# A change to a kernel

A Trainium2 kernel in raw Bass. Each change is traced through the code before it is run; then its result is given, and at the end why.

## The inputs

From the reference program:

~~~python
D_MODEL = 1024
BATCH = 1
SEQ = 1024
DEPTH = 1
MIX_WIDTH = D_MODEL
ATTN_HEAD_DIM = 64
ATTN_WIDTH = MIX_WIDTH // 2
ATTN_HEADS = ATTN_WIDTH // ATTN_HEAD_DIM
ATTN_KV_HEADS = ATTN_HEADS // 4
ATTN_KV_WIDTH = ATTN_KV_HEADS * ATTN_HEAD_DIM
WINDOW = 128
ATTN_BLOCK = 128
HGRN_KEY_DIM = 128
HGRN_WIDTH = MIX_WIDTH - ATTN_WIDTH
HGRN_HEADS = HGRN_WIDTH // HGRN_KEY_DIM
HGRN_VAL_DIM = HGRN_WIDTH // HGRN_HEADS
HGRN_KEY_WIDTH = HGRN_HEADS * HGRN_KEY_DIM
CHUNK = 64
IN_SPLITS = (ATTN_WIDTH, ATTN_KV_WIDTH, ATTN_KV_WIDTH, HGRN_KEY_WIDTH, HGRN_KEY_WIDTH, HGRN_WIDTH, HGRN_WIDTH)
IN_COLS = sum(IN_SPLITS)
IN_OFFSETS = tuple(int(s) for s in np.cumsum(IN_SPLITS)[:-1])
D_FF = ((8 * D_MODEL) // 3 + 255) // 256 * 256
CONV_WIDTH = 3
N_MOD = 6
EPS = 1e-6
POOL_WIDTH = D_MODEL // 2
POOL_WINDOWS = (2, 4, 8, 16)
N_POOL_GROUPS = len(POOL_WINDOWS)
POOL_GROUP_DIM = POOL_WIDTH // N_POOL_GROUPS
DIFF_HEAD_DIM = 64
N_DIFF_HEADS = D_MODEL // (4 * DIFF_HEAD_DIM)
def setup_inputs(seed=0):
    out = dict(first_inputs(seed))
    for name, value in second_inputs(seed + 1).items():
        if name != "x":
            out[name + "_2"] = value
    return out
def setup_inputs(seed=0):
    import zlib
    import numpy as np
    out = dict(_drawn_inputs(seed))
    spreads = {}
    factors = {'mix_norm_g': 3.098,
     'attn_sinks': 64.0,
     'attn_out_g': 9.968,
     'hgrn_lb_logits': 6.619,
     'hgrn_out_g': 5.482,
     'ffn_norm_g': 3.048,
     'conv_b': 8.0,
     'lam_q1_2': 5.934,
     'lam_k1_2': 5.034,
     'lam_q2_2': 64.0,
     'lam_k2_2': 64.0}
    for name, (base, spread) in spreads.items():
        noise = np.random.default_rng([zlib.crc32(name.encode()), seed]).standard_normal(out[name].shape)
        drawn = base * np.exp(spread * noise) if base else spread * noise
        out[name] = jnp.asarray(drawn.astype(out[name].dtype))
    for name, factor in factors.items():
        out[name] = (out[name] * factor).astype(out[name].dtype)
    return out
~~~

## The kernel

This version passes the check below. Parts that the changes do not touch are left out, as marked.

~~~python
import numpy as np
import concourse.bass as bass
from concourse import mybir
from concourse.alu_op_type import AluOpType as ALU
F32 = mybir.dt.float32
F32R = mybir.dt.float32r
U32 = mybir.dt.uint32
ACT = mybir.ActivationFunctionType
AX = mybir.AxisListType
P = 128
D = 1024
T = 1024
KD = D // P
NB = T // P
HALF = 512
FF = 2816
FT = FF // P
FG = FT // 2
EPS = 1e-6
HEADS = 4
DH = 64
WINDOWS = (2, 4, 8, 16)
LEVELS = 7
NEG = -1e30
FAR = 1e32
F_TINY = 2.0 ** -63
LAMBDA_INIT = 0.2
T_F, T_Q, T_I, T_G, T_QA, T_KA, T_VA = 0, 4, 8, 12, 16, 20, 21
IN_TILES = 22
M_SHIFT, M_SCALE, M_GATE, M_SHIFT_F, M_SCALE_F, M_GATE_F = (8 * n for n in range(6))
ADA_CHUNK = 512
ADA_FIRST = 4
ADA_REST = 8
COLS = {}
# ... lines 35 to 40 left out
NCOLS = _n
C_IDENT, C_AMASK, C_LMASK, C_DIST = 0, 128, 384, 384 + LEVELS * 64
C_CNT = C_DIST + T
C_SLOPE = C_CNT + 4 * 16
NCONST = C_SLOPE + 4
U_IN, U_OUT = 0, IN_TILES
U_FFN1 = U_OUT + KD
U_POOL = U_FFN1 + 6 * FG
U_GATE_A = U_POOL + 4
U_BR_A = U_GATE_A + KD
U_QKV = U_BR_A + 4
U_GATE_B = U_QKV + 12
U_BR_B = U_GATE_B + KD
U_OUT2 = U_BR_B + 4
U_FFN2 = U_OUT2 + KD
UNITS = U_FFN2 + 6 * FG
UPTO = {1: U_OUT, 2: U_OUT, 3: U_OUT, 4: U_FFN1, 5: U_POOL, 6: U_QKV, 7: U_GATE_B, 8: U_FFN2}
def build(nc, wstream, x_t, ada, cols_d, const_d, sinks_d, lams_d, pool_mix, x_spill, out, upto=99):
    base = 16512
    K = 1024
    def at(name, shape, dtype, offset):
        return nc.alloc_sbuf_tensor_at(name, shape, dtype, offset=base + offset)
    raw = [at(f"raw{s}", [P, 1024], F32, 4 * K * s) for s in range(2)]
    w_hi = [at(f"w_hi{s}", [P, 1024], F32R, 8 * K + 4 * K * s) for s in range(2)]
    w_lo = [at(f"w_lo{s}", [P, 1024], F32R, 16 * K + 4 * K * s) for s in range(2)]
    o = 24 * K
    def small(name, n):
        nonlocal o
        t = at(name, [P, n], F32, o)
        o += -(-4 * n // 32) * 32
        return t
# ... lines 72 to 78 left out
    mod = small("mod", 48)
# ... lines 80 to 110 left out
    h_hi = at("h_hi", [P, KD, T], F32R, A0)
    h_lo = at("h_lo", [P, KD, T], F32R, A0 + 32 * K)
# ... lines 113 to 115 left out
    xw = at("xw", [P, 26, T], F32, XW0)
    x = xw[:, 0:KD, :]
    W0 = XW0 + 32 * K
    def wk(name, shape, dtype, kib):
        return at(name, shape, dtype, W0 + int(kib * K))
# ... lines 121 to 123 left out
    sq = [wk(f"sq{s}", [P, T], F32, 64 + 4 * s) for s in range(2)]
    sq_sum = wk("sq_sum", [P, T], F32, 0)
# ... lines 126 to 129 left out
    act_hi = wk("act_hi", [P, 2, T], F32R, 44)
    act_lo = wk("act_lo", [P, 2, T], F32R, 52)
# ... lines 132 to 137 left out
    gated = wk("gated", [P, KD, T], F32, 32)
# ... lines 139 to 148 left out
    post_t = [wk(f"post_t{s}", [P, T], F32, 8 + 4 * s) for s in range(2)]
    mix_t = [wk(f"mix_t{s}", [P, T], F32, 64 + 4 * s) for s in range(2)]
    ps = [nc.alloc_psum_tensor(f"ps{s}", [P, T], F32) for s in range(4)]
    ident = const[:, C_IDENT:C_IDENT + P]
    def col(name, n=0, w=1):
        return cols[:, COLS[name][0] + n:COLS[name][0] + n + w]
    def colv(name):
        return cols[:, COLS[name][0]:COLS[name][0] + COLS[name][1]].rearrange("p (n a) -> p n a", a=1)
    def half(t, h):
        return t[:, h * HALF:(h + 1) * HALF]
    def sem(name):
        return nc.alloc_semaphore(name)
    class Chain:
        def __init__(self, eng, s):
            self.eng, self.s, self.base, self.n, self.i, self.per = eng, s, 0, 0, None, 0
        def value(self):
            return self.base + self.n if self.i is None else self.i * self.per + (self.base + self.n)
        def step(self, ins):
            ins.then_inc(self.s, 1)
            self.n += 1
        def wait(self, back=0):
            self.eng.wait_ge(self.s, self.value() - back if back else self.value())
        def enter(self, i, per):
            self.base, self.n, self.i, self.per = self.base + self.n, 0, i, per
        def leave(self, trips):
            assert self.n == self.per, (self.n, self.per)
            self.base, self.n, self.i = self.base + self.per * trips, 0, None
    raw_ready = [sem(f"raw_ready{s}") for s in range(2)]
    w_split = sem("w_split")
    unit_done = sem("unit_done")
# ... lines 179 to 182 left out
    ada_rest_ready, ada_rest_acc, ada_rest_sum, mod_rest = (sem("ada_rest_ready"), sem("ada_rest_acc"),
                                                            sem("ada_rest_sum"), sem("mod_rest"))
    sq_ready, sq_added, stat_ready, rms_ready, rinv_ready, rb_ready = (
        sem("sq_ready"), sem("sq_added"), sem("stat_ready"), sem("rms_ready"), sem("rinv_ready"), sem("rb_ready"))
    nrm_scaled, nrm_hi, h_ready = sem("nrm_scaled"), sem("nrm_hi"), sem("h_ready")
# ... lines 188 to 199 left out
    mixed_hi, mixed_ready = sem("mixed_hi"), sem("mixed_ready")
    x_back = sem("x_back")
    out_free = sem("out_free")
    ffn = [{n: sem(f"ffn{b}_{n}") for n in ("conv0", "conv", "silu", "act", "hi", "act_ready", "dn_full",
                                            "dn_free")} for b in (1, 2)]
    fin_x = sem("fin_x")
    spilled = sem("spilled")
    pl_free, pl_w, pl_pooled, pl_mixed, pl_hi, pl_ready = (
        sem(n) for n in ("pl_free", "pl_w", "pl_pooled", "pl_mixed", "pl_hi", "pl_ready"))
# ... lines 209 to 215 left out
    gb_free, bb_full, bb_free, mx_hi, mx_ready = (
        sem(n) for n in ("gb_free", "bb_full", "bb_free", "mx_hi", "mx_ready"))
    o2_free, x_back2, post_scaled, post_added = (
        sem(n) for n in ("o2_free", "x_back2", "post_scaled", "post_added"))
# ... lines 220 to 227 left out
    def _(sp):
        def load_unit(u, s, first=False):
            if not first:
                sp.wait_ge(w_split, 2 * u - 2)
            sp.dma_start(raw[s][:, :], wstream[u, :, :]).then_inc(raw_ready[s], 16)
        def load_ada(j, first=False):
            if not first:
                sp.wait_ge(ada_rest_acc, j)
            sp.dma_start(ada_rest[:, :, :], ada[ADA_FIRST + j, :, :, :]).then_inc(ada_rest_ready, 16)
        sp.dma_start(cols[:, :], cols_d).then_inc(cols_ready, 16)
        sp.dma_start(x, x_t).then_inc(x_ready, 16)
        for s in range(2):
            load_unit(s, s, first=True)
        sp.wait_ge(h_ready, KD)
        load_ada(0, first=True)
        with sp.Fori(1, ADA_REST) as i:
            for s in range(2):
                load_unit(2 * i + s, s)
            load_ada(i)
        with sp.Fori(ADA_REST, UPTO.get(upto, UNITS) // 2) as i:
            for s in range(2):
                load_unit(2 * i + s, s)
    @block.gpsimd
    def _(pool):
        pool.memset(ones[:, :], 1.0).then_inc(ones_ready, 1)
        pool.memset(eps[:, :], EPS).then_inc(eps_ready, 1)
        pool.wait_ge(ones_ready, 1)
        def split(u, s, i, first=False):
            pool.wait_ge(raw_ready[s], 16 * i + 16)
            if not first:
                pool.wait_ge(unit_done, u - 1)
            pool.tensor_tensor(w_hi[s][:, :], raw[s][:, :], ones[:, :].broadcast_to([P, 1024]),
                               ALU.mult).then_inc(w_split, 1)
            pool.wait_ge(w_split, 2 * u + 1)
            pool.tensor_tensor(w_lo[s][:, :], raw[s][:, :], w_hi[s][:, :].bitcast(F32),
                               ALU.subtract).then_inc(w_split, 1)
        for s in range(2):
            split(s, s, 0, first=True)
        with pool.Fori(1, UPTO.get(upto, UNITS) // 2) as i:
            for s in range(2):
                split(2 * i + s, s, i)
    @block.tensor
    def _(pe):
        def unit_tile(ps_out, s, nk, off, hi, lo, first_k=0, start=True, stop=True, count_last=False):
            for k in range(nk):
                wsl = slice(off + k * P, off + (k + 1) * P)
                a, z = start and k == 0, stop and k == nk - 1
                for h in range(2):
                    sl = slice(h * HALF, (h + 1) * HALF)
                    mm = pe.matmul(ps_out[:, sl], w_hi[s][:, wsl], hi[:, first_k + k, sl], start=a, stop=False)
                    if count_last and k == 0 and h == 0:
                        mm.then_inc(unit_done, 1)
                    pe.matmul(ps_out[:, sl], w_hi[s][:, wsl], lo[:, first_k + k, sl], start=False, stop=False)
                for h in range(2):
                    sl = slice(h * HALF, (h + 1) * HALF)
                    mm = pe.matmul(ps_out[:, sl], w_lo[s][:, wsl], hi[:, first_k + k, sl], start=False, stop=z)
            return mm
        def gemm_pair(i, u0, hi, lo, free):
            for s in range(2):
                pe.wait_ge(w_split, 2 * (2 * i + (u0 + s)) + 2)
                pe.wait_ge(free, 2 * i + (s + 1))
                unit_tile(ps[s], s, KD, 0, hi, lo).then_inc(unit_done, 1)
        def gemm(units, u0, hi, lo, free):
            with pe.Fori(0, units // 2) as i:
                gemm_pair(i, u0, hi, lo, free)
        def branch(u0, hi, lo, full, free):
            with pe.Fori(0, 2) as i:
                for s in range(2):
                    pe.wait_ge(w_split, 2 * (2 * i + (u0 + s)) + 2)
                    for n in range(2):
                        pe.wait_ge(free, 4 * i + (2 * s + n + 1))
                        unit_tile(ps[n], s, 4, n * 4 * P, hi, lo).then_inc(unit_done if n else full, 1)
        def norm(n, count_last=False):
            pe.wait_ge(sq_added, KD * (n + 1))
            for j in range(NB):
                mm = pe.matmul(ps[3][:, j:j + 1], sq_sum[:, j * P:(j + 1) * P], ones[:, :], start=True, stop=True)
                if count_last and j == 0:
                    mm.then_inc(unit_done, 1)
            mm.then_inc(stat_ready, 1)
            pe.wait_ge(rinv_ready, n + 1)
            for j in range(NB):
                mm = pe.matmul(ps[2][:, j * P:(j + 1) * P], rinv[:, j:j + 1].broadcast_to([P, P]), ident,
                               start=True, stop=True)
            mm.then_inc(rb_ready, 1)
        def transposes(dst, src, n=NB):
            for j in range(n):
                mm = pe.transpose(dst[:, j * P:(j + 1) * P], src[:, j * P:(j + 1) * P], ident)
            return mm
        pe.wait_ge(ones_ready, 1)
        pe.wait_ge(ada_first_acc, 1)
        for j in range(16):
            mm = pe.matmul(ps[3][:, 16 + j:17 + j], ada_acc4[:, j // 4, (j % 4) * P:(j % 4 + 1) * P], ones[:, :],
                           start=True, stop=True)
        mm.then_inc(ada_first_sum, 1)
        pe.wait_ge(const_ready, 16)
        norm(0)
        pe.wait_ge(h_ready, KD)
        pe.wait_ge(mod_first, 1)
        with pe.Fori(0, ADA_REST) as i:
            gemm_pair(i, U_IN, h_hi, h_lo, in_free)
            pe.wait_ge(ada_rest_acc, i + 1)
            for j in range(4):
                mm = pe.matmul(ps[3][:, j:j + 1], ada_acc[:, j * P:(j + 1) * P], ones[:, :], start=True, stop=True)
            mm.then_inc(ada_rest_sum, 1)
        with pe.Fori(ADA_REST, IN_TILES // 2) as i:
            gemm_pair(i, U_IN, h_hi, h_lo, in_free)
        if upto < 2:
            return
        pe.wait_ge(in_free, IN_TILES + 2)
        pe.wait_ge(mod_rest, ADA_REST)
        k_f, b_c, d_s, p_s = hb[:, 0, :], hb[:, 1, :], (hb[:, 2, :], hb[:, 3, :]), (hb[:, 4, :], hb[:, 5, :])
        k_e, k_tok, q_e, v_tok, s_t, state, v_stage = (hb[:, n, :] for n in (6, 7, 8, 9, 10, 11, 13))
# ... lines 340 to 389 left out
        def window(n, first=False):
# ... lines 391 to 423 left out
        window(0, first=True)
# ... lines 425 to 428 left out
        for g in range(HEADS):
            pe.wait_ge(at_out, g - 1) if g >= 2 else None
            for n in range(NB):
                mm = pe.transpose(ps[g % 2][:, n * P:(n + 1) * P], at_oall[:, n, g, :], ident)
            mm.then_inc(at_ot, 1)
        if upto < 4:
            return
        pe.wait_ge(mixed_ready, KD)
        gemm(KD, U_OUT, h_hi, h_lo, out_free)
        norm(1)
        if upto < 5:
            return
        def ffn_phase(f, u0, hready):
            pe.wait_ge(h_ready, hready)
            def up(t, k, unit, late=False):
                pe.wait_ge(w_split, 2 * unit + 2)
                unit_tile(ps[2 * t + k], k, KD, 0, h_hi, h_lo, count_last=late).then_inc(unit_done, 1)
            def down(i, unit):
                pe.wait_ge(f["act_ready"], 2 * i)
                pe.wait_ge(w_split, 2 * unit + 4)
                for n in range(KD):
                    if n >= 2:
                        pe.wait_ge(f["dn_free"], 8 * i + (n - 9))
                    for s in range(2):
                        mm = unit_tile(ps[2 + n % 2], s, 1, n * P, act_hi, act_lo, first_k=s,
                                       start=(s == 0), stop=(s == 1))
                        if n == KD - 1 and s == 0:
                            mm.then_inc(unit_done, 1)
                    mm.then_inc(f["dn_full"], 1)
            for t in range(2):
                for k in range(2):
                    up(t, k, u0 + 2 * t + k)
            with pe.Fori(1, FG) as i:
                pe.wait_ge(f["act"], 2 * i - 1)
                for k in range(2):
                    up(0, k, 6 * i + (u0 + k - 2))
                down(i, 6 * i + u0)
                for k in range(2):
                    pe.wait_ge(f["dn_free"], 8 * i + (k - 1))
                    up(1, k, 6 * i + (u0 + 2 + k), late=(k == 0))
            down(FG, u0 + 6 * FG - 2)
        ffn_phase(ffn[0], U_FFN1, 2 * KD)
        norm(2, count_last=True)
        norm(3)
        if upto < 6:
            return
        pe.wait_ge(h_ready, 3 * KD)
        gemm(4, U_POOL, h_hi, h_lo, pl_free)
        pe.wait_ge(pl_w, 16)
        for g in range(4):
            pe.wait_ge(pl_pooled, g + 1)
            pe.wait_ge(pl_ready, g - 1) if g >= 2 else None
            for h in range(2):
                mm = pe.matmul(half(ps[2 + g % 2], h), pool_w[:, g, :], half(pool_d, h), start=True, stop=True)
# ... lines 483 to 490 left out
        for t in range(4):
            pe.wait_ge(vd_ready, t - 1) if t >= 2 else None
            transposes(ps[t % 2], vt[:, t, :]).then_inc(vd_t, 1)
        pe.wait_ge(vd_ready, 4)
# ... lines 495 to 520 left out
        if upto < 8:
            return
        pe.wait_ge(df_out, HEADS)
        gemm(KD, U_GATE_B, h_hi, h_lo, gb_free)
        pe.wait_ge(do_ready, 4)
        branch(U_BR_B, do_hi, do_lo, bb_full, bb_free)
        pe.wait_ge(mx_ready, KD)
        gemm(KD, U_OUT2, h_hi, h_lo, o2_free)
        norm(4)
        norm(5)
        if upto < 9:
            return
        ffn_phase(ffn[1], U_FFN2, 4 * KD)
        norm(6)
    @block.scalar
    def _(act):
        chain = Chain(act, act_chain)
        def norm(n, src, ready, ntiles=KD):
            for k in range(KD):
                ready(k)
                if k >= 2:
                    act.wait_ge(sq_added, KD * n + k - 1)
                act.activation(sq[k % 2][:, :], src[:, k, :], ACT.Square).then_inc(sq_ready, 1)
            act.wait_ge(stat_ready, n + 1)
            act.activation(rms[:, :], ps[3][:, 0:NB], ACT.Sqrt, bias=eps[:, :], scale=1.0 / D).then_inc(rms_ready, 1)
        def norm_split(m, shift=None):
            for k in range(KD):
                act.wait_ge(nrm_scaled, KD * m + k + 1)
                act.activation(h_hi[:, k, :], sq[k % 2][:, :], ACT.Identity,
                               bias=(mod[:, shift + k:shift + k + 1] if shift is not None else 0.0)).then_inc(nrm_hi, 1)
        for j in range(ADA_FIRST):
            act.dma_start(ada_first[:, j, :, :], ada[j, :, :, :]).then_inc(ada_first_ready[j], 16)
# ... lines 553 to 560 left out
        act.wait_ge(eps_ready, 1)
        norm(0, x, lambda k: act.wait_ge(x_ready, 16))
        act.wait_ge(mod_first, 1)
        norm_split(0, M_SHIFT)
# ... lines 565 to 611 left out
        def window(n, first=False):
            lo = P if first else 0
            for j in range(2):
                act.wait_ge(at_m, 2 * n + (j + 1))
                for g in range(HEADS):
                    part = at_p[j][:, g * 256 + lo:(g + 1) * 256]
                    act.activation(part, part, ACT.Exp, bias=at_neg[:, 4 * j + g:4 * j + g + 1],
                                   accum_out=at_sum[:, 4 * j + g:4 * j + g + 1])
                act.activation(at_es[:, 4 * j:4 * j + 4], at_es[:, 4 * j:4 * j + 4], ACT.Exp).then_inc(at_e, 1)
                act.wait_ge(at_t, 2 * n + (j + 1))
                act.activation(p_t[j][:, 4 * lo:], ps[2][:, 4 * lo:], ACT.Copy).then_inc(at_pt, 1)
        window(0, first=True)
# ... lines 624 to 627 left out
        for g in range(HEADS):
            act.wait_ge(at_ot, g + 1)
            act.activation(xw[:, T_QA + g, :], ps[g % 2][:, :], ACT.Copy, scale=col("attn_g", g)).then_inc(at_out, 1)
        if upto < 4:
            return
# ... lines 633 to 635 left out
        for k in range(KD):
            act.activation(h_hi[:, k, :], xw[:, T_G + k, :], ACT.Copy).then_inc(mixed_hi, 1)
        norm(1, x, lambda k: act.wait_ge(out_free, 2 + k + 1))
        norm_split(1, M_SHIFT_F)
        if upto < 5:
            return
        def ffn_phase(f, conv, u0):
            def tile(i, t, tail=False):
                act.wait_ge(unit_done, u0 + 2 * t + 1 if tail else 6 * i + (u0 + 4 * t - 1))
                if conv:
                    act.wait_ge(cols_ready, 16)
                    act.activation(conv_u[:, :], ps[2 * t][:, :], ACT.Identity, scale=colv("cw2")[:, 2 * i + t, :],
                                   bias=colv("cb")[:, 2 * i + t, :]).then_inc(f["conv0"], 1)
                    act.wait_ge(f["conv"], 2 * i + (t + 1))
                    act.activation(silu_u[:, :], conv_u[:, :], ACT.Silu).then_inc(f["silu"], 1)
                else:
                    act.activation(silu_u[:, :], ps[2 * t][:, :], ACT.Silu).then_inc(f["silu"], 1)
                act.wait_ge(f["act"], 2 * i + (t + 1))
                if not tail:
                    act.wait_ge(f["dn_full"], 8 * i)
                act.activation(act_hi[:, t, :], act_f[:, :], ACT.Copy).then_inc(f["hi"], 1)
            for t in range(2):
                tile(0, t, tail=True)
            with act.Fori(1, FG) as i:
                for t in range(2):
                    tile(i, t)
        ffn_phase(ffn[0], True, U_FFN1)
        norm(2, x, lambda k: act.wait_ge(ffn[0]["dn_free"], 8 * (FG - 1) + k + 1))
        norm(3, x, lambda k: act.wait_ge(fin_x, k + 1))
        norm_split(2)
        if upto < 6:
# ... lines 667 to 670 left out
        with act.Fori(0, 2) as i:
            for s in range(2):
                act.wait_ge(unit_done, 2 * i + (U_POOL + s + 1))
                act.wait_ge(h_ready, 3 * KD)
                act.activation(pool_p[:, 2 * i + s, :], ps[s][:, :], ACT.Copy).then_inc(pl_free, 1)
        for g in range(4):
            act.wait_ge(pl_mixed, g + 1)
            act.activation(br_hi[:, g, :], ps[2 + g % 2][:, :], ACT.Copy, scale=col("pool_scale", g)).then_inc(pl_hi, 1)
        act.sem_inc(ga_free, 2)
        with act.Fori(0, KD // 2) as i:
            for s in range(2):
                act.wait_ge(unit_done, 2 * i + (U_GATE_A + s + 1))
                act.wait_ge(pl_pooled, 4)
                act.activation(gated[:, 2 * i + s, :], ps[s][:, :], ACT.Sigmoid).then_inc(ga_free, 1)
        if upto < 7:
            return
        act.wait_ge(ba_free, KD + 2)
        act.sem_inc(qkv_free, 2)
        for base_t, sc, dst in ((0, DH ** -0.5, xw[:, 0:4, :]), (4, 1.0, xw[:, 4:8, :]), (8, 1.0, vt)):
# ... lines 690 to 698 left out
        with act.Fori(0, HEADS) as h:
            act.activation(df_k[:, :], xw[:, 4 + h, :], ACT.Copy)
            act.activation(df_q[:, 0, :], xw[:, h, 0:P], ACT.Copy).then_inc(df_qs, 1)
            for i in range(NB):
# ... lines 703 to 708 left out
                if i + 1 < NB:
                    act.activation(df_q[:, (i + 1) % 2, :], xw[:, h, (i + 1) * P:(i + 2) * P], ACT.Copy).then_inc(df_qs, 1)
                act.wait_ge(df_t, NB * h + (i + 1))
                act.activation(df_at[:, 0:i + 1, :], ps[2][:, 0:nk].rearrange("p (n f) -> p n f", f=P),
                               ACT.Copy).then_inc(df_atr, 1)
                act.wait_ge(df_pv, NB * h + (i + 1))
                act.activation(df_o[:, i, :], ps[3][:, 0:P], ACT.Copy, scale=df_rec[:, 0:1]).then_inc(df_oc, 1)
            act.wait_ge(df_sq, h + 1)
            act.activation(df_rms[:, :], df_ssq[:, :], ACT.Sqrt, bias=eps[:, :], scale=1.0 / P).then_inc(df_root, 1)
            act.wait_ge(lam_exp, 2)
            act.wait_ge(df_ot, h + 1)
            act.activation(xw[:, h, :], ps[2][:, :], ACT.Copy, scale=subln8[:, :]).then_inc(df_out, 1)
        if upto < 8:
            return
        act.wait_ge(df_out, HEADS)
        for t in range(4):
            act.activation(do_hi[:, t, :], xw[:, t, :], ACT.Copy).then_inc(do_hi_ready, 1)
        act.sem_inc(gb_free, 2)
        with act.Fori(0, KD // 2) as i:
            for s in range(2):
                act.wait_ge(unit_done, 2 * i + (U_GATE_B + s + 1))
                act.wait_ge(do_ready, 4)
                act.activation(xw[:, 2 * i + s, :], ps[s][:, :], ACT.Sigmoid).then_inc(gb_free, 1)
        for n in range(KD):
            act.wait_ge(bb_free, 2 + n + 1)
            act.activation(h_hi[:, n, :], gated[:, n, :], ACT.Copy).then_inc(mx_hi, 1)
        act.wait_ge(bb_free, KD + 2)
        act.dma_start(x, x_spill).then_inc(x_back2, 16)
        act.sem_inc(o2_free, 2)
        with act.Fori(0, KD // 2) as i:
            for s in range(2):
                act.wait_ge(unit_done, 2 * i + (U_OUT2 + s + 1))
                act.wait_ge(mx_ready, KD)
                act.activation(gated[:, 2 * i + s, :], ps[s][:, :], ACT.Copy).then_inc(o2_free, 1)
        norm(4, gated, lambda k: act.wait_ge(o2_free, 2 + k + 1))
        norm(5, x, lambda k: act.wait_ge(post_added, k + 1))
        norm_split(3)
        if upto < 9:
            return
        ffn_phase(ffn[1], False, U_FFN2)
        norm(6, y_acc, lambda k: act.wait_ge(ffn[1]["dn_free"], 8 * (FG - 1) + k + 1))
        for k in range(KD):
            act.wait_ge(post_added, KD + k + 1)
            act.dma_start(out[:, k, :], x[:, k, :]).then_inc(stored, 16)
        act.wait_ge(stored, 16 * KD)
    @block.vector
    def _(dve):
        chain = Chain(dve, dve_chain)
        def norm(n):
            for k in range(KD):
                dve.wait_ge(sq_ready, KD * n + k + 1)
                if k == 0:
                    dve.tensor_copy(sq_sum[:, :], sq[0][:, :]).then_inc(sq_added, 1)
                else:
                    dve.wait_ge(sq_added, KD * n + k)
                    dve.tensor_tensor(sq_sum[:, :], sq_sum[:, :], sq[k % 2][:, :], ALU.add).then_inc(sq_added, 1)
            dve.wait_ge(rms_ready, n + 1)
            dve.reciprocal(rinv[:, :], rms[:, :]).then_inc(rinv_ready, 1)
            dve.wait_ge(rb_ready, n + 1)
        def norm_split(m, src, gain, shift=None):
            def low(k):
                dve.wait_ge(nrm_hi, KD * m + k + 1)
                if shift is None:
                    ins = dve.tensor_tensor(h_lo[:, k, :], sq[k % 2][:, :], h_hi[:, k, :].bitcast(F32), ALU.subtract)
                else:
                    ins = dve.scalar_tensor_tensor(h_lo[:, k, :], sq[k % 2][:, :], mod[:, shift + k:shift + k + 1],
                                                   h_hi[:, k, :].bitcast(F32), ALU.add, ALU.subtract)
                ins.then_inc(h_ready, 1)
            for k in range(KD):
                if k >= 2:
                    low(k - 2)
                    dve.wait_ge(h_ready, KD * m + k - 1)
                dve.scalar_tensor_tensor(sq[k % 2][:, :], src[:, k, :], gain(k), ps[2][:, :], ALU.mult,
                                         ALU.mult).then_inc(nrm_scaled, 1)
            low(KD - 2)
            low(KD - 1)
# ... lines 785 to 796 left out
        chain.step(dve.tensor_scalar(neg_lam[:, :], neg_lam[:, :], -LAMBDA_INIT, None, ALU.add))
        def ada_sum(dst, src, inc=None):
            w = ADA_CHUNK // 2
            for k in range(KD):
# ... lines 801 to 815 left out
            ada_sum(ada_acc4[:, j, :], ada_first[:, j, :, :], ada_first_acc if j == ADA_FIRST - 1 else None)
        dve.wait_ge(ada_first_sum, 1)
        chain.step(dve.tensor_tensor(mod[:, 0:16], ps[3][:, 16:32], col("ada_b", 0, 16), ALU.add))
        chain.wait()
        dve.scalar_tensor_tensor(gain_m[:, :], mod[:, M_SCALE:M_SCALE + 8], 1.0, col("mix_g", 0, 8), ALU.add,
                                 ALU.mult).then_inc(mod_first, 1)
        norm(0)
        dve.wait_ge(mod_first, 1)
        norm_split(0, x, lambda k: gain_m[:, k:k + 1], M_SHIFT)
        mod_v = mod[:, 16:48].rearrange("p (j n) -> p j n", n=4)
        ada_b_v = col("ada_b", 16, 32).rearrange("p (j n) -> p j n", n=4)
        with dve.Fori(0, ADA_REST) as j:
            chain.enter(j, 2 * KD - 1)
# ... lines 829 to 832 left out
            dve.tensor_tensor(mod_v[:, j, :], ps[3][:, 0:4], ada_b_v[:, j, :], ALU.add).then_inc(mod_rest, 1)
        dve.wait_ge(mod_rest, ADA_REST)
        dve.scalar_tensor_tensor(gain_f[:, :], mod[:, M_SCALE_F:M_SCALE_F + 8], 1.0, col("ffn_g", 0, 8), ALU.add,
                                 ALU.mult).then_inc(mod_rest, 1)
# ... lines 837 to 839 left out
        k_e, q_e, s_t, state, resets = (hb[:, n, :] for n in (6, 8, 10, 11, 12))
        dve.wait_ge(in_free, IN_TILES + 2)
        chain.step(dve.memset(resets, 1.0))
        chain.step(dve.memset(s_t, 0.0))
# ... lines 844 to 856 left out
        def copy_scores(h, lv):
            dve.wait_ge(const_ready, 16)
            dve.wait_ge(hg_s, 8 * h + (lv + 1))
            if lv:
                dve.wait_ge(hg_cp, 8 * h + lv)
            m = P >> (lv + 1)
            dst = s_t.rearrange("p (c b a m) -> p c b a m", c=NB, a=2, m=m)[:, :, :, 1, :]
            msk = lmask[:, lv, :].rearrange("p (a b m) -> p a b m", a=1, m=m).broadcast_to([P, NB, P // (2 * m), m])
            dat = ps[3][:, (lv % 2) * HALF:(lv % 2 + 1) * HALF].rearrange("p (c b m) -> p c b m", c=NB, m=m)
            dve.copy_predicated(dst, msk, dat).then_inc(hg_cp, 1)
# ... lines 867 to 874 left out
            def diffs(lv):
                m = P >> (lv + 1)
                dst = d_s[(lv + 1) % 2].rearrange("p (b a m) -> p b a m", a=2, m=m)
                b4 = b_c.rearrange("p (b a m) -> p b a m", a=2, m=m)
                mid = b4[:, :, 0, m - 1:m].broadcast_to([P, T // (2 * m), m])
                dve.tensor_tensor(dst[:, :, 0, :], mid, b4[:, :, 0, :], ALU.subtract)
                dve.tensor_tensor(dst[:, :, 1, :], b4[:, :, 1, :], mid, ALU.subtract).then_inc(hg_d, 1)
# ... lines 882 to 926 left out
        def hg_gate(h):
            dve.wait_ge(hg_ot, h + 1)
            dve.scalar_tensor_tensor(xw[:, T_G + h, :], ps[h % 2][:, :], col("hgrn_g", h), xw[:, T_G + h, :], ALU.mult,
                                     ALU.mult).then_inc(hg_done, 1)
# ... lines 931 to 948 left out
        WIN = 10
        def window(n, first=False):
# ... lines 951 to 980 left out
        window(0, first=True)
# ... lines 982 to 998 left out
        for k in range(KD):
            dve.wait_ge(mixed_hi, k + 1)
            dve.tensor_tensor(h_lo[:, k, :], xw[:, T_G + k, :], h_hi[:, k, :].bitcast(F32),
                              ALU.subtract).then_inc(mixed_ready, 1)
        dve.wait_ge(mod_rest, ADA_REST + 1)
        dve.wait_ge(x_back, 16)
        gate_m = mod[:, M_GATE:M_GATE + 8].rearrange("p (n a) -> p n a", a=1)
        gate_f = mod[:, M_GATE_F:M_GATE_F + 8]
        dve.sem_inc(out_free, 2)
        with dve.Fori(0, KD // 2) as i:
            for s in range(2):
                dve.wait_ge(unit_done, 2 * i + (U_OUT + s + 1))
                dve.scalar_tensor_tensor(xw[:, 2 * i + s, :], ps[s][:, :], gate_m[:, 2 * i + s, :], xw[:, 2 * i + s, :],
                                         ALU.mult, ALU.add).then_inc(out_free, 1)
        norm(1)
        norm_split(1, x, lambda k: gain_f[:, k:k + 1], M_SHIFT_F)
        if upto < 5:
            return
        def ffn_phase(f, conv, u0, residual):
            def product(i, t, first=False):
                u, v = ps[2 * t], ps[2 * t + 1]
                if conv:
                    dve.wait_ge(f["conv0"], 2 * i + (t + 1))
                    chain.step(dve.scalar_tensor_tensor(conv_u[:, 1:], u[:, 0:T - 1], colv("cw1")[:, 2 * i + t, :],
                                                        conv_u[:, 1:], ALU.mult, ALU.add))
                    chain.wait()
                    dve.scalar_tensor_tensor(conv_u[:, 2:], u[:, 0:T - 2], colv("cw0")[:, 2 * i + t, :],
                                             conv_u[:, 2:], ALU.mult, ALU.add).then_inc(f["conv"], 1)
                dve.wait_ge(f["silu"], 2 * i + (t + 1))
                dve.wait_ge(unit_done, u0 + 2 * t + 2 if first else 6 * i + (u0 + 4 * t))
                if not (first and t == 0):
                    dve.wait_ge(f["act_ready"], 2 * i + t)
                dve.tensor_tensor(act_f[:, :], silu_u[:, :], v[:, :], ALU.mult).then_inc(f["act"], 1)
            def low(i, t):
                dve.wait_ge(f["hi"], 2 * i + (t + 1))
                dve.tensor_tensor(act_lo[:, t, :], act_f[:, :], act_hi[:, t, :].bitcast(F32),
                                  ALU.subtract).then_inc(f["act_ready"], 1)
            def down(i):
                for n in range(KD):
                    dve.wait_ge(f["dn_full"], 8 * i + (n - 7))
                    residual(n, ps[2 + n % 2]).then_inc(f["dn_free"], 1)
            per = 2 if conv else 0
            for t in range(2):
                product(0, t, first=True)
                low(0, t)
            with dve.Fori(1, FG) as i:
                chain.enter(i - 1, per)
                product(i, 0)
                down(i)
                low(i, 0)
                product(i, 1)
                low(i, 1)
                chain.leave(FG - 1)
            down(FG)
        ffn_phase(ffn[0], True, U_FFN1,
                  lambda n, acc: dve.scalar_tensor_tensor(x[:, n, :], acc[:, :], gate_f[:, n:n + 1], x[:, n, :],
                                                          ALU.mult, ALU.add))
        norm(2)
        for k in range(KD):
            dve.scalar_tensor_tensor(x[:, k, :], x[:, k, :], col("final_g", k), ps[2][:, :], ALU.mult,
                                     ALU.mult).then_inc(fin_x, 1)
        norm(3)
        dve.wait_ge(fin_x, KD)
        norm_split(2, x, lambda k: col("pre_g", k))
        if upto < 6:
            return
        dve.wait_ge(pl_free, 2 + 4)
        for g, w in enumerate(WINDOWS):
            p = pool_p[:, g, :]
# ... lines 1068 to 1155 left out
        def mixed_low(n):
            dve.wait_ge(mx_hi, n + 1)
            dve.tensor_tensor(h_lo[:, n, :], gated[:, n, :], h_hi[:, n, :].bitcast(F32),
                              ALU.subtract).then_inc(mx_ready, 1)
        for n in range(KD):
            if n % 2:
                dve.wait_ge(unit_done, U_BR_B + n // 2 + 1)
            else:
                dve.wait_ge(bb_full, n // 2 + 1)
            chain.step(dve.tensor_tensor(mix_t[n % 2][:, :], ps[n % 2][:, :], xw[:, n, :], ALU.mult))
            chain.wait()
            dve.tensor_tensor(gated[:, n, :], gated[:, n, :], mix_t[n % 2][:, :], ALU.add).then_inc(bb_free, 1)
            if n:
                mixed_low(n - 1)
        mixed_low(KD - 1)
        def post(m, y, gain, tmp):
            for k in range(KD):
                if k >= 2:
                    dve.wait_ge(post_added, KD * m + k - 1)
                dve.scalar_tensor_tensor(tmp[k % 2][:, :], y[:, k, :], col(gain, k), ps[2][:, :], ALU.mult,
                                         ALU.mult).then_inc(post_scaled, 1)
                if k:
                    dve.wait_ge(post_scaled, KD * m + k)
                    dve.tensor_tensor(x[:, k - 1, :], x[:, k - 1, :], tmp[(k - 1) % 2][:, :],
                                      ALU.add).then_inc(post_added, 1)
            dve.wait_ge(post_scaled, KD * m + KD)
            dve.tensor_tensor(x[:, KD - 1, :], x[:, KD - 1, :], tmp[(KD - 1) % 2][:, :], ALU.add).then_inc(post_added, 1)
        norm(4)
        dve.wait_ge(x_back2, 16)
        post(0, gated, "post_g", post_t)
        norm(5)
        norm_split(3, x, lambda k: col("fpre_g", k))
        if upto < 9:
            return
        dve.memset(y_acc[:, :, :], 0.0).then_inc(y_zero, 1)
        dve.wait_ge(y_zero, 1)
        ffn_phase(ffn[1], False, U_FFN2,
                  lambda n, acc: dve.tensor_tensor(y_acc[:, n, :], y_acc[:, n, :], acc[:, :], ALU.add))
        norm(6)
        post(1, y_acc, "fpost_g", sq)
    block_cm.__exit__(None, None, None)
def constants():
    t = np.zeros((P, NCONST), np.float32)
# ... lines 1199 to 1204 left out
        second = r[(r // m) % 2 == 1]
# ... lines 1206 to 1213 left out
def columns(v):
    return np.ascontiguousarray(np.asarray(v, np.float32).reshape(-1, P).T)
def up_units(w):
    k, n = w.shape
    return w.reshape(k // P, P, n // P, P).transpose(2, 1, 0, 3).reshape(n // P, P, k)
def branch_units(w):
    u = up_units(w)
    return u.reshape(KD // 2, 2, P, HALF).transpose(0, 2, 1, 3).reshape(KD // 2, P, D)
def ffn_units(first, second, down):
    a, b, d = up_units(first), up_units(second), down.reshape(FT, P, D)
    order = [a[0], b[0], a[1], b[1]]
    for i in range(1, FG):
        order += [a[2 * i], b[2 * i], d[2 * i - 2], d[2 * i - 1], a[2 * i + 1], b[2 * i + 1]]
    return np.stack(order + [d[FT - 2], d[FT - 1]])
def kernel(**inputs):
    import concourse.bacc as bacc
# ... lines 1230 to 1264 left out
    args = {k: nc.dram_tensor(k, a.shape, mybir.dt.from_np(a.dtype), kind="ExternalInput").ap()
            for k, a in arrays.items()}
    args["x_spill"] = nc.dram_tensor("x_spill", (P, KD, T), F32, kind="Internal").ap()
    args["out"] = nc.dram_tensor("out", (P, KD, T), F32, kind="ExternalOutput").ap()
# ... lines 1269 to 1273 left out
~~~

## The check

Each version is built for the chip and then run in the instruction-level simulator with its race detector on. The run must end, and the outputs must be finite and agree with the reference within bounds. A version can fail by a data race, a semaphore race, a deadlock, NaN or inf, wrong values, a read of memory that it has not written, or a refusal by the build. The simulator fills memory that was never written with NaN and refuses most reads of bytes that still belong to an earlier tile. The race detector takes semaphore waits and drains, with what follows from them, as order. Queue order serves between TensorE's matmuls and transposes, except in the row-tile case below; on another engine it does not order a compute instruction's write after an earlier compute instruction's read, whatever the distance. It also counts as data races, when nothing orders them, two engines on one PSUM bank and 32-partition quadrant, reads included; two matmuls from different row tiles of one tiling mode into one bank and quadrant; and two Pool instructions in which different Q7 cores both read or both write the same 16 partitions, the cores being counted from each operand's start partition. A wait on an engine's compute instruction covers its earlier compute instructions. Most reads of SBUF or PSUM bytes last written under another tensor's name are refused, padding included.

## Change 1, to the kernel above

~~~diff
--- before.py
+++ after.py
@@ -268,15 +268,13 @@
                 split(2 * i + s, s, i)
     @block.tensor
     def _(pe):
-        def unit_tile(ps_out, s, nk, off, hi, lo, first_k=0, start=True, stop=True, count_last=False):
+        def unit_tile(ps_out, s, nk, off, hi, lo, first_k=0, start=True, stop=True):
             for k in range(nk):
                 wsl = slice(off + k * P, off + (k + 1) * P)
                 a, z = start and k == 0, stop and k == nk - 1
                 for h in range(2):
                     sl = slice(h * HALF, (h + 1) * HALF)
-                    mm = pe.matmul(ps_out[:, sl], w_hi[s][:, wsl], hi[:, first_k + k, sl], start=a, stop=False)
-                    if count_last and k == 0 and h == 0:
-                        mm.then_inc(unit_done, 1)
+                    pe.matmul(ps_out[:, sl], w_hi[s][:, wsl], hi[:, first_k + k, sl], start=a, stop=False)
                     pe.matmul(ps_out[:, sl], w_hi[s][:, wsl], lo[:, first_k + k, sl], start=False, stop=False)
                 for h in range(2):
                     sl = slice(h * HALF, (h + 1) * HALF)
@@ -287,8 +285,16 @@
                 pe.wait_ge(w_split, 2 * (2 * i + (u0 + s)) + 2)
                 pe.wait_ge(free, 2 * i + (s + 1))
                 unit_tile(ps[s], s, KD, 0, hi, lo).then_inc(unit_done, 1)
-        def gemm(units, u0, hi, lo, free):
-            with pe.Fori(0, units // 2) as i:
+        def first_pair(u0, hi, lo, ready, count, dst=(ps[0], ps[1])):
+            pe.wait_ge(w_split, 2 * u0 + 4)
+            for k in range(KD):
+                pe.wait_ge(ready, count + k + 1)
+                for s in range(2):
+                    mm = unit_tile(dst[s], s, 1, k * P, hi, lo, first_k=k, start=(k == 0), stop=(k == KD - 1))
+                    if k == KD - 1:
+                        mm.then_inc(unit_done, 1)
+        def gemm(units, u0, hi, lo, free, first=0):
+            with pe.Fori(first, units // 2) as i:
                 gemm_pair(i, u0, hi, lo, free)
         def branch(u0, hi, lo, full, free):
             with pe.Fori(0, 2) as i:
@@ -297,12 +303,10 @@
                     for n in range(2):
                         pe.wait_ge(free, 4 * i + (2 * s + n + 1))
                         unit_tile(ps[n], s, 4, n * 4 * P, hi, lo).then_inc(unit_done if n else full, 1)
-        def norm(n, count_last=False):
+        def norm(n):
             pe.wait_ge(sq_added, KD * (n + 1))
             for j in range(NB):
                 mm = pe.matmul(ps[3][:, j:j + 1], sq_sum[:, j * P:(j + 1) * P], ones[:, :], start=True, stop=True)
-                if count_last and j == 0:
-                    mm.then_inc(unit_done, 1)
             mm.then_inc(stat_ready, 1)
             pe.wait_ge(rinv_ready, n + 1)
             for j in range(NB):
@@ -321,15 +325,15 @@
         mm.then_inc(ada_first_sum, 1)
         pe.wait_ge(const_ready, 16)
         norm(0)
-        pe.wait_ge(h_ready, KD)
         pe.wait_ge(mod_first, 1)
-        with pe.Fori(0, ADA_REST) as i:
+        first_pair(U_IN, h_hi, h_lo, h_ready, 0)
+        with pe.Fori(1, ADA_REST + 1) as i:
             gemm_pair(i, U_IN, h_hi, h_lo, in_free)
-            pe.wait_ge(ada_rest_acc, i + 1)
+            pe.wait_ge(ada_rest_acc, i)
             for j in range(4):
                 mm = pe.matmul(ps[3][:, j:j + 1], ada_acc[:, j * P:(j + 1) * P], ones[:, :], start=True, stop=True)
             mm.then_inc(ada_rest_sum, 1)
-        with pe.Fori(ADA_REST, IN_TILES // 2) as i:
+        with pe.Fori(ADA_REST + 1, IN_TILES // 2) as i:
             gemm_pair(i, U_IN, h_hi, h_lo, in_free)
         if upto < 2:
             return
@@ -433,31 +437,28 @@
             mm.then_inc(at_ot, 1)
         if upto < 4:
             return
-        pe.wait_ge(mixed_ready, KD)
-        gemm(KD, U_OUT, h_hi, h_lo, out_free)
+        first_pair(U_OUT, h_hi, h_lo, mixed_ready, 0)
+        gemm(KD, U_OUT, h_hi, h_lo, out_free, first=1)
         norm(1)
         if upto < 5:
             return
         def ffn_phase(f, u0, hready):
-            pe.wait_ge(h_ready, hready)
-            def up(t, k, unit, late=False):
+            def up(t, k, unit):
                 pe.wait_ge(w_split, 2 * unit + 2)
-                unit_tile(ps[2 * t + k], k, KD, 0, h_hi, h_lo, count_last=late).then_inc(unit_done, 1)
+                unit_tile(ps[2 * t + k], k, KD, 0, h_hi, h_lo).then_inc(unit_done, 1)
             def down(i, unit):
                 pe.wait_ge(f["act_ready"], 2 * i)
-                pe.wait_ge(w_split, 2 * unit + 4)
                 for n in range(KD):
+                    s = n // 4
+                    if n % 4 == 0:
+                        pe.wait_ge(w_split, 2 * unit + 2 * s + 2)
                     if n >= 2:
                         pe.wait_ge(f["dn_free"], 8 * i + (n - 9))
-                    for s in range(2):
-                        mm = unit_tile(ps[2 + n % 2], s, 1, n * P, act_hi, act_lo, first_k=s,
-                                       start=(s == 0), stop=(s == 1))
-                        if n == KD - 1 and s == 0:
-                            mm.then_inc(unit_done, 1)
-                    mm.then_inc(f["dn_full"], 1)
-            for t in range(2):
-                for k in range(2):
-                    up(t, k, u0 + 2 * t + k)
+                    unit_tile(ps[2 + n % 2], s, 2, (n % 4) * 2 * P, act_hi, act_lo).then_inc(
+                        unit_done if n % 4 == 3 else f["dn_full"], 1)
+            first_pair(u0, h_hi, h_lo, h_ready, hready)
+            for k in range(2):
+                up(1, k, u0 + 2 + k)
             with pe.Fori(1, FG) as i:
                 pe.wait_ge(f["act"], 2 * i - 1)
                 for k in range(2):
@@ -465,15 +466,15 @@
                 down(i, 6 * i + u0)
                 for k in range(2):
                     pe.wait_ge(f["dn_free"], 8 * i + (k - 1))
-                    up(1, k, 6 * i + (u0 + 2 + k), late=(k == 0))
+                    up(1, k, 6 * i + (u0 + 2 + k))
             down(FG, u0 + 6 * FG - 2)
-        ffn_phase(ffn[0], U_FFN1, 2 * KD)
-        norm(2, count_last=True)
+        ffn_phase(ffn[0], U_FFN1, KD)
+        norm(2)
         norm(3)
         if upto < 6:
             return
-        pe.wait_ge(h_ready, 3 * KD)
-        gemm(4, U_POOL, h_hi, h_lo, pl_free)
+        first_pair(U_POOL, h_hi, h_lo, h_ready, 2 * KD)
+        gemm(4, U_POOL, h_hi, h_lo, pl_free, first=1)
         pe.wait_ge(pl_w, 16)
         for g in range(4):
             pe.wait_ge(pl_pooled, g + 1)
@@ -524,18 +525,18 @@
         gemm(KD, U_GATE_B, h_hi, h_lo, gb_free)
         pe.wait_ge(do_ready, 4)
         branch(U_BR_B, do_hi, do_lo, bb_full, bb_free)
-        pe.wait_ge(mx_ready, KD)
-        gemm(KD, U_OUT2, h_hi, h_lo, o2_free)
+        first_pair(U_OUT2, h_hi, h_lo, mx_ready, 0, dst=(ps[2], ps[3]))
+        gemm(KD, U_OUT2, h_hi, h_lo, o2_free, first=1)
         norm(4)
         norm(5)
         if upto < 9:
             return
-        ffn_phase(ffn[1], U_FFN2, 4 * KD)
+        ffn_phase(ffn[1], U_FFN2, 3 * KD)
         norm(6)
     @block.scalar
     def _(act):
         chain = Chain(act, act_chain)
-        def norm(n, src, ready, ntiles=KD):
+        def norm(n, src, ready):
             for k in range(KD):
                 ready(k)
                 if k >= 2:
@@ -652,7 +653,7 @@
                     act.activation(silu_u[:, :], ps[2 * t][:, :], ACT.Silu).then_inc(f["silu"], 1)
                 act.wait_ge(f["act"], 2 * i + (t + 1))
                 if not tail:
-                    act.wait_ge(f["dn_full"], 8 * i)
+                    act.wait_ge(unit_done, 6 * i + (u0 + 2))
                 act.activation(act_hi[:, t, :], act_f[:, :], ACT.Copy).then_inc(f["hi"], 1)
             for t in range(2):
                 tile(0, t, tail=True)
@@ -735,12 +736,12 @@
         act.wait_ge(bb_free, KD + 2)
         act.dma_start(x, x_spill).then_inc(x_back2, 16)
         act.sem_inc(o2_free, 2)
-        with act.Fori(0, KD // 2) as i:
-            for s in range(2):
-                act.wait_ge(unit_done, 2 * i + (U_OUT2 + s + 1))
-                act.wait_ge(mx_ready, KD)
-                act.activation(gated[:, 2 * i + s, :], ps[s][:, :], ACT.Copy).then_inc(o2_free, 1)
-        norm(4, gated, lambda k: act.wait_ge(o2_free, 2 + k + 1))
+        act.wait_ge(mx_ready, KD)
+        def out2_tile(k):
+            act.wait_ge(unit_done, U_OUT2 + k + 1)
+            act.activation(gated[:, k, :], ps[k % 2 if k >= 2 else 2 + k][:, :], ACT.Copy).then_inc(o2_free, 1)
+            act.wait_ge(o2_free, 2 + k + 1)
+        norm(4, gated, out2_tile)
         norm(5, x, lambda k: act.wait_ge(post_added, k + 1))
         norm_split(3)
         if upto < 9:
@@ -754,14 +755,16 @@
     @block.vector
     def _(dve):
         chain = Chain(dve, dve_chain)
-        def norm(n):
-            for k in range(KD):
-                dve.wait_ge(sq_ready, KD * n + k + 1)
-                if k == 0:
-                    dve.tensor_copy(sq_sum[:, :], sq[0][:, :]).then_inc(sq_added, 1)
-                else:
-                    dve.wait_ge(sq_added, KD * n + k)
-                    dve.tensor_tensor(sq_sum[:, :], sq_sum[:, :], sq[k % 2][:, :], ALU.add).then_inc(sq_added, 1)
+        def add_square(n, k):
+            dve.wait_ge(sq_ready, KD * n + k + 1)
+            if k == 0:
+                dve.tensor_copy(sq_sum[:, :], sq[0][:, :]).then_inc(sq_added, 1)
+            else:
+                dve.wait_ge(sq_added, KD * n + k)
+                dve.tensor_tensor(sq_sum[:, :], sq_sum[:, :], sq[k % 2][:, :], ALU.add).then_inc(sq_added, 1)
+        def norm(n, added=KD - 1):
+            for k in range(added, KD):
+                add_square(n, k)
             dve.wait_ge(rms_ready, n + 1)
             dve.reciprocal(rinv[:, :], rms[:, :]).then_inc(rinv_ready, 1)
             dve.wait_ge(rb_ready, n + 1)
@@ -819,7 +822,7 @@
         chain.wait()
         dve.scalar_tensor_tensor(gain_m[:, :], mod[:, M_SCALE:M_SCALE + 8], 1.0, col("mix_g", 0, 8), ALU.add,
                                  ALU.mult).then_inc(mod_first, 1)
-        norm(0)
+        norm(0, added=0)
         dve.wait_ge(mod_first, 1)
         norm_split(0, x, lambda k: gain_m[:, k:k + 1], M_SHIFT)
         mod_v = mod[:, 16:48].rearrange("p (j n) -> p j n", n=4)
@@ -1002,19 +1005,20 @@
                               ALU.subtract).then_inc(mixed_ready, 1)
         dve.wait_ge(mod_rest, ADA_REST + 1)
         dve.wait_ge(x_back, 16)
-        gate_m = mod[:, M_GATE:M_GATE + 8].rearrange("p (n a) -> p n a", a=1)
+        gate_m = mod[:, M_GATE:M_GATE + 8]
         gate_f = mod[:, M_GATE_F:M_GATE_F + 8]
         dve.sem_inc(out_free, 2)
-        with dve.Fori(0, KD // 2) as i:
-            for s in range(2):
-                dve.wait_ge(unit_done, 2 * i + (U_OUT + s + 1))
-                dve.scalar_tensor_tensor(xw[:, 2 * i + s, :], ps[s][:, :], gate_m[:, 2 * i + s, :], xw[:, 2 * i + s, :],
-                                         ALU.mult, ALU.add).then_inc(out_free, 1)
+        for n in range(KD):
+            dve.wait_ge(unit_done, U_OUT + n + 1)
+            dve.scalar_tensor_tensor(x[:, n, :], ps[n % 2][:, :], gate_m[:, n:n + 1], x[:, n, :],
+                                     ALU.mult, ALU.add).then_inc(out_free, 1)
+            if n:
+                add_square(1, n - 1)
         norm(1)
         norm_split(1, x, lambda k: gain_f[:, k:k + 1], M_SHIFT_F)
         if upto < 5:
             return
-        def ffn_phase(f, conv, u0, residual):
+        def ffn_phase(f, conv, u0, last_norm, residual):
             def product(i, t, first=False):
                 u, v = ps[2 * t], ps[2 * t + 1]
                 if conv:
@@ -1033,10 +1037,15 @@
                 dve.wait_ge(f["hi"], 2 * i + (t + 1))
                 dve.tensor_tensor(act_lo[:, t, :], act_f[:, :], act_hi[:, t, :].bitcast(F32),
                                   ALU.subtract).then_inc(f["act_ready"], 1)
-            def down(i):
+            def down(i, unit, last=False):
                 for n in range(KD):
-                    dve.wait_ge(f["dn_full"], 8 * i + (n - 7))
+                    if n % 4 == 3:
+                        dve.wait_ge(unit_done, unit + (n // 4 + 1))
+                    else:
+                        dve.wait_ge(f["dn_full"], 6 * i + (n - n // 4 - 5))
                     residual(n, ps[2 + n % 2]).then_inc(f["dn_free"], 1)
+                    if last and n:
+                        add_square(last_norm, n - 1)
             per = 2 if conv else 0
             for t in range(2):
                 product(0, t, first=True)
@@ -1044,19 +1053,21 @@
             with dve.Fori(1, FG) as i:
                 chain.enter(i - 1, per)
                 product(i, 0)
-                down(i)
+                down(i, 6 * i + u0)
                 low(i, 0)
                 product(i, 1)
                 low(i, 1)
                 chain.leave(FG - 1)
-            down(FG)
-        ffn_phase(ffn[0], True, U_FFN1,
+            down(FG, u0 + 6 * FG - 2, last=True)
+        ffn_phase(ffn[0], True, U_FFN1, 2,
                   lambda n, acc: dve.scalar_tensor_tensor(x[:, n, :], acc[:, :], gate_f[:, n:n + 1], x[:, n, :],
                                                           ALU.mult, ALU.add))
         norm(2)
         for k in range(KD):
             dve.scalar_tensor_tensor(x[:, k, :], x[:, k, :], col("final_g", k), ps[2][:, :], ALU.mult,
                                      ALU.mult).then_inc(fin_x, 1)
+            if k:
+                add_square(3, k - 1)
         norm(3)
         dve.wait_ge(fin_x, KD)
         norm_split(2, x, lambda k: col("pre_g", k))
@@ -1168,7 +1179,7 @@
             if n:
                 mixed_low(n - 1)
         mixed_low(KD - 1)
-        def post(m, y, gain, tmp):
+        def post(m, y, gain, tmp, squares=None):
             for k in range(KD):
                 if k >= 2:
                     dve.wait_ge(post_added, KD * m + k - 1)
@@ -1178,18 +1189,20 @@
                     dve.wait_ge(post_scaled, KD * m + k)
                     dve.tensor_tensor(x[:, k - 1, :], x[:, k - 1, :], tmp[(k - 1) % 2][:, :],
                                       ALU.add).then_inc(post_added, 1)
+                if squares is not None and k >= 2:
+                    add_square(squares, k - 2)
             dve.wait_ge(post_scaled, KD * m + KD)
             dve.tensor_tensor(x[:, KD - 1, :], x[:, KD - 1, :], tmp[(KD - 1) % 2][:, :], ALU.add).then_inc(post_added, 1)
-        norm(4)
+        norm(4, added=0)
         dve.wait_ge(x_back2, 16)
-        post(0, gated, "post_g", post_t)
-        norm(5)
+        post(0, gated, "post_g", post_t, squares=5)
+        norm(5, added=KD - 2)
         norm_split(3, x, lambda k: col("fpre_g", k))
         if upto < 9:
             return
         dve.memset(y_acc[:, :, :], 0.0).then_inc(y_zero, 1)
         dve.wait_ge(y_zero, 1)
-        ffn_phase(ffn[1], False, U_FFN2,
+        ffn_phase(ffn[1], False, U_FFN2, 6,
                   lambda n, acc: dve.tensor_tensor(y_acc[:, n, :], y_acc[:, n, :], acc[:, :], ALU.add))
         norm(6)
         post(1, y_acc, "fpost_g", sq)
@@ -1220,7 +1233,8 @@
     u = up_units(w)
     return u.reshape(KD // 2, 2, P, HALF).transpose(0, 2, 1, 3).reshape(KD // 2, P, D)
 def ffn_units(first, second, down):
-    a, b, d = up_units(first), up_units(second), down.reshape(FT, P, D)
+    a, b = up_units(first), up_units(second)
+    d = down.reshape(FG, 2, P, 2, 4, P).transpose(0, 3, 2, 4, 1, 5).reshape(FT, P, D)
     order = [a[0], b[0], a[1], b[1]]
     for i in range(1, FG):
         order += [a[2 * i], b[2 * i], d[2 * i - 2], d[2 * i - 1], a[2 * i + 1], b[2 * i + 1]]
~~~

### Trace

1. The diff in order.
- `unit_tile` loses `count_last`. `first_pair` is new: k outermost, both slots, `dst` ps[0]/ps[1] by default. `gemm` gains `first`.
- PE `norm` loses its `unit_done` increment.
- The U_IN loops become 1..8 and 9..10, with `ada_rest_acc >= i`.
- U_OUT, both FFNs, U_POOL and U_OUT2 start with `first_pair`. U_OUT2's pair goes to ps[2]/ps[3].
- `down` uses slot s = n//4 and splits its increments between `unit_done` and `dn_full`. ACT's act_hi guard and DVE's `down` waits follow, and `ffn_units` repacks `d`.
- ACT merges the U_OUT2 evacuation into norm(4).
- DVE splits out `add_square` and interleaves it in U_OUT, the last `down`, the final-gain loop and `post`. The U_OUT evacuation is unrolled.

2. Is a weight slot released too early or counted wrongly in `first_pair`? It waits `w_split >= 2*u0+4`. The split of unit u0+1 needs `unit_done >= u0`, so only units before u0 must be done and there is no cycle. At k=7, s=0's last matmul brings `unit_done` to u0+1 and s=1's brings it to u0+2. The split of u0+2 waits `unit_done >= u0+1`, when slot 0 has no reader left. `start` holds only at k=0 per 512-column bank, and the two `dst` tensors occupy four separate banks. This closes.

3. Does a ready count cover the operand? `low(k)` waits `nrm_hi`, then increments `h_ready`, in order 0..7, so k+1 implies both h_hi[k] and h_lo[k]. norm_split 0..3 end at 8, 16, 24 and 32. The bases are 0, KD, 2KD and 3KD for IN, FFN1, POOL and FFN2, so FFN1 waits 9..16 and FFN2 waits 25..32. `mixed_ready` and `mx_ready` start at 0 and have the same form.

4. `first_pair` drops the `free` wait, so who read its banks last?
- U_IN is the first printed use of ps[0]/ps[1].
- U_OUT: ACT copied ps[g%2] with `at_out`. mixed_hi 1 is later on ACT, and mixed_ready 1 waits for it. `hg_gate` reads on DVE precede mixed_ready on DVE.
- FFN and POOL: the DVE/ACT evacuations lead through the squares and the norm to the first `h_ready`.
- While DVE still reads ps[2] in norm_split, PE writes only ps[0]/ps[1]. The following `up(1, k)` writes ps[2]/ps[3] after all eight `h_ready`, so those reads are complete.

5. U_IN loop. Pair 1 waits `in_free` 3 and 4, meaning tiles 0 and 1 are evacuated under the existing numbering. Sum number i waits `ada_rest_acc >= i`: 1 at i=1, 8 at i=8, eight sums as before. Could the later sums deadlock SP? Units 2j are loaded after load_ada(j-1), which waits acc j-1. If chunk j-2 needs the preceding sum j-2, that sum follows pair j-2. The dependency runs backwards, so no cycle appears. Units 16 and 17 for i=8 come from SP's second loop, after load_ada(7), which needs acc 7 and hence at most sum 6. The second loop does pairs 9 and 10, 22 tiles in all. The lines of DVE's accumulation loop are left out.

6. FFN `down`. Units at i=1 are u0+6 and u0+7, in slots 0 and 1 because u0 is even (30 for FFN1). n=0..3 use slot 0, n=4..7 slot 1, offset (n%4)*256 + k*128. Host: `(FG,2,P,2,4,P)` transposed `(0,3,2,4,1,5)` gives (group, half, row, n4, ktile, column). A row is thus n4*256 + ktile*128 + column, which matches, with ktile paired to act_hi[:, k]. The size 11*2*128*1024 equals FF*D.

7. Counts. `dn_full` gets n=0,1,2,4,5,6. DVE waits `6*i + (n - n//4 - 5)`: at i=1 this is 1,2,3,4,5,6; at i=2 it starts at 7; at i=11 it ends at 66. For n=3 and 7 it waits `unit + 1` and `unit + 2`, exactly PE's increments. The final unit base u0+64 ends at u0+66, replacing the increment once made by the next matmul. PE's `dn_free >= 8*i+n-9` and ACT's 81..88 for norm(2) stay valid, since `dn_free` is still eight per group.

8. ACT's act_hi guard: `unit_done >= 6*i+u0+2` is the n=7 matmul of down(i). Completed in PE order, it ends all reads of act_hi and act_lo for the previous pair. DVE's act_lo write follows `hi`, hence the same event.

9. Could ps[2]/ps[3] collide in `down`? n=0,1 follow `act_ready >= 2*i`, which follows the product that read ps[3] and the earlier reads of ps[2]. up(1,0) waits dn_free 7 at i=1 (n=6, ps[2]); up(1,1) waits 8 (n=7, ps[3]).

10. Do interleaved squares deadlock? In the last `down`, add_square(2, n-1) follows residual n. ACT's square n-1 needs only dn_free for tile n-1 and `sq_added` for tile n-3, both earlier in DVE order. U_OUT has the same shape: out_free reaches 3 at n=0, freeing pair 1 s=0. `post` at k has added x up to k-1 and takes square k-2; norm(5) takes 6 and 7. All other norms with the default take only 7, while norm(0) and norm(4) take all eight.

11. Is sq_sum overwritten too soon? It sits at W0+0, over xw tile 8. In the last `down`, DVE first waits for a PE increment behind `act_ready >= 22`, so act_f, silu_u and conv_u are finished even if their left-out placements overlap it. Between norms 2/3 and 4/5, DVE has waited `rms_ready`, behind PE's reads of sq_sum. post_t (W0+8..16) does not overlap sq (W0+64..72). In norm(3), ACT's first sq writes wait `fin_x`, which is later on DVE than the last sq reads.

12. U_OUT2. While DVE still reads branch results in ps[0]/ps[1], PE writes ps[2]/ps[3]. Their earlier ACT readers ended with df_out 4, awaited by PE, and DVE readers precede mx_ready on DVE. Pair 1 needs o2_free 3. ACT adds 2 only after `bb_free >= 10`, so the branch reads of ps[0]/ps[1] are over. Pair 2 needs 5 and 6, meaning tiles 2 and 3 left ps[0] and ps[1]. `ps[k % 2 if k >= 2 else 2 + k]` reads ps[2],ps[3],ps[0],ps[1] and so on, matching PE. Does writing gated race with mixed_low? `act.wait_ge(mx_ready, KD)` closes that and ACT's own h_hi copies too, because mixed_low waits mx_hi. sq overlays mix_t, but bb_free 10 ends those reads. The square follows `o2_free >= 2+k+1`, so its read of gated is ordered.

13. PE norm writes of ps[3] wait sq_added, behind the residual or evacuation read of ps[3]. ps[2] is written after rinv_ready, a DVE instruction behind `post`'s reads of ps[2]. The rule that banks must be guarded against any second engine, stated in the Trainium skill on PSUM, holds here. `gate_m[:, n:n + 1]` is a [P,1] scalar, and x is the same view of xw.

14. No fault was found. The riskiest new access is PE's first U_OUT2 pair in ps[2]/ps[3] without a free wait. It is closed by `pe.wait_ge(ready, count + k + 1)` on mx_ready together with the earlier df_out wait. The residual risk is in the omitted input evacuation and ada lines. The forecast is a pass.

Verdict before the run: it passes the check (chance of passing: 86 in 100).

### Result

The version passed the check.

## Why change 1 passed

A near version deadlocked:

~~~text
DeadlockException: Deadlock detected!
simulate(): machine quiescent with 43 timeline(s) still parked — deadlock:
  core 0 I-1326: parked on SemWait { wait: SyncWait { sync_type: semaphore, id: 129, ant_name: Some("h_ready"), wait_mode: sem_ge_imm, wait_value: Some(17), wait_reg: None }, receive_overhead_ns: 29 }
  core 0 I-1344: parked on DeviceA
~~~

From that version to this one:

~~~diff
--- before.py
+++ after.py
@@ -286,10 +286,10 @@
                 pe.wait_ge(free, 2 * i + (s + 1))
                 unit_tile(ps[s], s, KD, 0, hi, lo).then_inc(unit_done, 1)
-        def first_pair(u0, hi, lo, ready, count):
+        def first_pair(u0, hi, lo, ready, count, dst=(ps[0], ps[1])):
             pe.wait_ge(w_split, 2 * u0 + 4)
             for k in range(KD):
                 pe.wait_ge(ready, count + k + 1)
                 for s in range(2):
-                    mm = unit_tile(ps[s], s, 1, k * P, hi, lo, first_k=k, start=(k == 0), stop=(k == KD - 1))
+                    mm = unit_tile(dst[s], s, 1, k * P, hi, lo, first_k=k, start=(k == 0), stop=(k == KD - 1))
                     if k == KD - 1:
                         mm.then_inc(unit_done, 1)
@@ -469,10 +469,10 @@
                     up(1, k, 6 * i + (u0 + 2 + k))
             down(FG, u0 + 6 * FG - 2)
-        ffn_phase(ffn[0], U_FFN1, 2 * KD)
+        ffn_phase(ffn[0], U_FFN1, KD)
         norm(2)
         norm(3)
         if upto < 6:
             return
-        first_pair(U_POOL, h_hi, h_lo, h_ready, 3 * KD)
+        first_pair(U_POOL, h_hi, h_lo, h_ready, 2 * KD)
         gemm(4, U_POOL, h_hi, h_lo, pl_free, first=1)
         pe.wait_ge(pl_w, 16)
@@ -526,5 +526,5 @@
         pe.wait_ge(do_ready, 4)
         branch(U_BR_B, do_hi, do_lo, bb_full, bb_free)
-        first_pair(U_OUT2, h_hi, h_lo, mx_ready, 0)
+        first_pair(U_OUT2, h_hi, h_lo, mx_ready, 0, dst=(ps[2], ps[3]))
         gemm(KD, U_OUT2, h_hi, h_lo, o2_free, first=1)
         norm(4)
@@ -532,5 +532,5 @@
         if upto < 9:
             return
-        ffn_phase(ffn[1], U_FFN2, 4 * KD)
+        ffn_phase(ffn[1], U_FFN2, 3 * KD)
         norm(6)
     @block.scalar
@@ -740,5 +740,5 @@
         def out2_tile(k):
             act.wait_ge(unit_done, U_OUT2 + k + 1)
-            act.activation(gated[:, k, :], ps[k % 2][:, :], ACT.Copy).then_inc(o2_free, 1)
+            act.activation(gated[:, k, :], ps[k % 2 if k >= 2 else 2 + k][:, :], ACT.Copy).then_inc(o2_free, 1)
             act.wait_ge(o2_free, 2 + k + 1)
         norm(4, gated, out2_tile)
~~~

The easiest thing to break is the threshold of the new per-tile wait. `first_pair` waits `pe.wait_ge(ready, count + k + 1)`, so `count` must be what the semaphore held before this phase's eight increments. The old FFN code waited once for the total: 2 * KD = 16. DVE's norm_split 0 and 1 bring `h_ready` to 8 and then 16, so `ffn_phase(ffn[0], U_FFN1, KD)` waits 9 to 16, one tile at a time.

The near version kept the old total as the base, `ffn_phase(ffn[0], U_FFN1, 2 * KD)`. Its first wait is then 16 + 0 + 1 = 17, exactly the `wait_value: Some(17)` on `h_ready` in the message. The 17th increment comes only from norm_split(2), after the FFN whose matmuls PE has not issued, so the cycle cannot open.

The sites `first_pair(U_POOL, ..., 3 * KD)` and `ffn_phase(ffn[1], U_FFN2, 4 * KD)` had the same error (first waits 25 and 33); neither was reached, so they are not run. The passing code uses 2 * KD and 3 * KD, giving 17 to 24 and 25 to 32. The deciding rule comes from the code: a ge wait needs that many increments to be reachable before it. The message confirms it.

On a chip. No chip run of this version is shown, and a pass in the simulator leaves that open.

The trace in hindsight. The forecast was right. Step 3 decided it: it recounted norm_split 0 to 3 as ending at 8, 16, 24 and 32 and matched the bases 0, KD, 2KD and 3KD, the very numbers the near version got wrong. Step 5 rested on left-out lines for DVE's ada accumulation and the input evacuation; the pass settles these for the simulator only. Step 11 did not depend on the unseen placement of act_f, silu_u and conv_u, since it argued from order even if they overlap sq_sum. Step 14's choice of riskiest access, the U_OUT2 pair, was not where this near version stopped.

To carry over. When one wait for a phase's total is replaced by per-tile waits of the form `count + k + 1`, check at every call site that `count` is the semaphore's value before the phase, not the old total after it.
